# A change to a kernel

A Trainium2 kernel in raw Bass. Each change is traced through the code before it is run; then its result is given, and at the end why.

## The inputs

From the reference program:

~~~python
D_MODEL = 1024
BATCH = 1
SEQ = 1024
DEPTH = 1
MIX_WIDTH = D_MODEL
GDN_WIDTH = MIX_WIDTH // 2
GDN_HEAD_DIM = 64
GDN_HEADS = GDN_WIDTH // GDN_HEAD_DIM
GDN_CHUNK = 64
CONV_K = 5
SGU_WIDTH = MIX_WIDTH - GDN_WIDTH
SGU_GROUPS = 4
SGU_GROUP_DIM = SGU_WIDTH // SGU_GROUPS
SGU_CHUNK = 128
FF_DIM = 4 * D_MODEL
EPS = 1e-6
SPLIT_SIZES = (GDN_WIDTH, GDN_WIDTH, GDN_WIDTH, GDN_WIDTH,
               GDN_HEADS, GDN_HEADS, GDN_HEADS, GDN_HEADS,
               SGU_WIDTH, SGU_WIDTH)
SPLIT_POINTS = tuple(int(s) for s in np.cumsum(SPLIT_SIZES)[:-1])
IN_COLS = sum(SPLIT_SIZES)
_first_inputs = first_inputs
_narrow_inputs = first_inputs
CHUNK = 64
SSM_WIDTH = D_MODEL // 2
SSM_GROUP = 16
SSM_GROUPS = SSM_WIDTH // SSM_GROUP
SSM_STATE = 64
CONV_WIDTH = D_MODEL // 2
CONV_K_2 = 3
FFN_HIDDEN = ((8 * D_MODEL // 3 + 255) // 256) * 256
IN_COLS_2 = SSM_WIDTH + 3 * CONV_WIDTH + 2 * D_MODEL
ALPHA = (2.0 * DEPTH) ** 0.25
BETA = (8.0 * DEPTH) ** -0.25
def setup_inputs(seed=0):
    out = dict(first_inputs(seed))
    for name, value in second_inputs(seed + 1).items():
        if name != "x":
            out[name + "_2"] = value
    return out
def setup_inputs(seed=0):
    import zlib
    import numpy as np
    out = dict(_drawn_inputs(seed))
    spreads = {}
    factors = {'glu_b_2': 2.921}
    for name, (base, spread) in spreads.items():
        noise = np.random.default_rng([zlib.crc32(name.encode()), seed]).standard_normal(out[name].shape)
        drawn = base * np.exp(spread * noise) if base else spread * noise
        out[name] = __import__('jax').numpy.asarray(drawn.astype(out[name].dtype))
    for name, factor in factors.items():
        out[name] = (out[name] * factor).astype(out[name].dtype)
    return out
~~~

## The kernel

This version passes the check below. Parts that the changes do not touch are left out, as marked.

~~~python
from contextlib import ExitStack
import numpy as np
# ... lines 3 to 8 stand in the diff
P = 128
SEQ = 1024
D = 1024
NT = SEQ // P
KT = D // P
BANKS = 8
# ... lines 15 to 18 left out
FF = 4096
# ... lines 20 to 31 left out
F2_ROUNDS = F2 // 256
# ... lines 33 to 38 left out
LEVELS = 7
MASKS = 2 * LEVELS + 4
# ... lines 41 to 61 left out
G_MIXT = G_GDN + NT * GDN_ROUND
G_WOUT = G_MIXT + 8
G_NORM2 = G_WOUT + 16
G_FF = G_NORM2 + 16
FF_ROUND = 24
FF_ROUNDS = FF // 512
# ... lines 68 to 77 left out
G_WO = G_MRG + MRG_ROUNDS * MRG_ROUND
G_LN1 = G_WO + 16
G_F2 = G_LN1 + 16
F2_ROUND = 24
def build(nc, A, out, consts):
    with ExitStack() as ctx:
# ... lines 84 to 89 stand in the diff
            size = int(np.prod(shape))
            assert at + size <= WORDS
            v = sb[0:parts, at:at + size]
            if len(shape) == 2:
                v = v.rearrange("p (a b) -> p a b", b=shape[1])
# ... lines 95 to 100 stand in the diff
        ring = [area(AT_W, 8, 512), area(AT_W + 4096, 8, 512)]
        ring_wide = [area(AT_W, 4, 1024), area(AT_W + 4096, 4, 1024)]
        masks = area(AT_CONST, MASKS, P)
        ident, ones = masks[:, 2 * LEVELS + 2, :], masks[:, 2 * LEVELS + 3, :]
        at = AT_CONST + MASKS * P
        gain = area(at, D)
        shift = area(at + D, D)
        at += 2 * D
        ssum = area(at, NT)
        rstd = area(at + 8, NT)
        mean = area(at + 16, NT)
# ... lines 112 to 162 left out
        gd = AT_H
        KTr = area(gd, HEADS, P, parts=HD)
        QTr = area(gd + 1024, HEADS, P, parts=HD)
        QdT = area(gd + 2048, HEADS, P, parts=HD)
# ... lines 167 to 174 stand in the diff
        YA = area(AT_WORK + 4096, WT, SEQ)
        M = area(AT_WORK + 8192, KT, SEQ)
        gT = area(AT_WORK + 8192, WT, SEQ)
        T2 = AT_WORK + 16384
        zp = [area(T2 + 1280 * b, 10 * P) for b in range(2)]
# ... lines 180 to 187 stand in the diff
        taps2 = area(at2 + 32, WT, 3)
        bias_now = area(at2 + 44, 2, 2)
# ... lines 190 to 247 left out
        full = [sem(f"full{b}") for b in range(BANKS)]
        drained = [sem(f"drained{b}") for b in range(BANKS)]
        consts_in = sem("consts_in")
        x_in = sem("x_in")
        slab_in = [sem(f"slab_in{b}") for b in range(2)]
# ... lines 253 to 281 left out
        gdn_step = sem("gdn_step")
        gdn_over = sem("gdn_over")
# ... lines 284 to 289 stand in the diff
            g = start + k
            use = g // BANKS
            return g % BANKS, (use if i is None else i * (per // BANKS) + use)
        def wait_full(eng, start, k, i=None, per=0):
            b, use = where(start, k, i, per)
            eng.wait_ge(full[b], use + 1)
            return b
        def wait_drained(eng, start, k, i=None, per=0):
            b, use = where(start, k, i, per)
            eng.wait_ge(drained[b], use + 1)
        def wait_bank(eng, start, k, i=None, per=0):
            b, use = where(start, k, i, per)
# ... lines 302 to 307 stand in the diff
        last_f2 = G_F2 + (F2_ROUNDS - 1) * F2_ROUND
        w_in, w_out, w_ff1, w_ff2 = A["w_in"], A["w_out"], A["w_ff1"], A["w_ff2"]
# ... lines 310 to 319 left out
        def _(sp):
            xv = A["x"].rearrange("(p j) d -> p j d", j=NT)
            for h in range(2):
                sp.dma_start(X[:, 4 * h:4 * h + 4, :], xv[:, 4 * h:4 * h + 4, :]).then_inc(x_in, 16)
            sp.dma_start(gain, A["norm_mix"].partition_broadcast(P)).then_inc(gain_in, 16)
            sp.dma_start(masks, consts).then_inc(consts_in, 16)
            sp.dma_start(conv_taps, A["conv_wT"].rearrange("(t p) k -> p t k", p=P)).then_inc(consts_in, 16)
            sp.dma_start(sgu_vg, A["sgu_v_norm"].partition_broadcast(P)).then_inc(consts_in, 16)
            sp.dma_start(sgu_og, A["sgu_out_norm"].partition_broadcast(P)).then_inc(consts_in, 16)
            sp.dma_start(sgu_bt, A["sgu_bT"]).then_inc(consts_in, 16)
            sp.dma_start(gdn_gain, A["gdn_norm"].partition_broadcast(P)).then_inc(consts_in, 16)
            sp.dma_start(dt_row[:, 0:8], A["dt_bias_fwd"].partition_broadcast(P)).then_inc(consts_in, 16)
            sp.dma_start(dt_row[:, 8:16], A["dt_bias_bwd"].partition_broadcast(P)).then_inc(consts_in, 16)
            sp.dma_start(alog_row[:, 0:8], A["a_log_fwd"].partition_broadcast(P)).then_inc(consts_in, 16)
            sp.dma_start(alog_row[:, 8:16], A["a_log_bwd"].partition_broadcast(P)).then_inc(consts_in, 16)
            sp.dma_start(wgate, w_in[:, 4 * GW:4 * GW + 32].rearrange("(k p) n -> p k n", p=P)).then_inc(wgate_in, 16)
            for n, c0 in enumerate(slab_cols):
                if n >= 2:
                    wait_full(sp, *slab_last[n - 2])
                sp.dma_start(ring[n % 2], w_in[:, c0:c0 + 512].rearrange("(k p) n -> p k n", p=P)
                             ).then_inc(slab_in[n % 2], 16)
                if n == 4:
                    wait_drained(sp, G_QKV, 47)
                    sp.dma_start(sgu_w, A["sgu_wT"].rearrange("g s t -> s g t")).then_inc(sguw_in, 16)
# ... lines 344 to 346 left out
            for h in range(2):
                sp.dma_start(ring[h], w_out[:, 512 * h:512 * h + 512].rearrange("(k p) n -> p k n", p=P)
# ... lines 349 to 361 stand in the diff
            wi2 = A["w_in_2"].rearrange("(k p) n -> p k n", p=P)
            wait_full(sp, last_ff, 7)
            sp.dma_start(ring[0], wi2[:, :, 0:512]).then_inc(slab_in[0], 16)
# ... lines 365 to 372 stand in the diff
            for dst, name in ((b_re, "b_re"), (b_im, "b_im"), (c_re, "c_re"), (c_im, "c_im")):
                sp.dma_start(dst, A[name]).then_inc(ssm_in, 16)
            sp.dma_start(iota, A["counts"].partition_broadcast(SSM_P)).then_inc(ssm_in, 16)
            sp.dma_start(d_row, A["ssm_d"].partition_broadcast(P)).then_inc(ssm_in, 16)
            sp.dma_start(u_row, A["b_in"].rearrange("(a n) -> a n", a=1)[0, 0:W2].partition_broadcast(P)).then_inc(ssm_in, 16)
            sp.wait_ge(norm_rows, 24)
            sp.dma_start(gain, A["ln1_g"].partition_broadcast(P)).then_inc(gain_in, 16)
            sp.dma_start(shift, A["ln1_b"].partition_broadcast(P)).then_inc(gain_in, 16)
# ... lines 381 to 386 left out
            sp.dma_start(ring[0], wi2[:, :, 1024:1536]).then_inc(slab_in[0], 16)
            wait_full(sp, G_HCB, 7)
            sp.dma_start(ring[1], wi2[:, :, 1536:2048]).then_inc(slab_in[1], 16)
            wait_full(sp, G_HCB, 15)
            sp.dma_start(ring[0][:, 0:4, :], A["glu_w"].rearrange("(k p) n -> p k n", p=P)).then_inc(slab_in[0], 16)
            wsv = A["w_ssm_out"].rearrange("(k p) (n c) -> p k n c", p=P, c=4)
            wcv = A["w_conv_out"].rearrange("(k p) (n c) -> p k n c", p=P, c=4)
            with sp.Fori(0, MRG_ROUNDS) as i:
                wait_full(sp, G_MRG - MRG_ROUND, 13, i, MRG_ROUND)
                sp.dma_start(ring[1][:, :, 0:256], wi2[:, :, bass.ds(i * 256 + 2048, 256)]).then_inc(slab_in[1], 16)
                sp.dma_start(ring[1][:, :, 256:512], wi2[:, :, bass.ds(i * 256 + 3072, 256)]).then_inc(slab_in[1], 16)
                wait_full(sp, G_MRG - MRG_ROUND, 15, i, MRG_ROUND)
                sp.dma_start(ring[0][:, 0:4, 0:256].rearrange("p k (n c) -> p k n c", c=4), wsv[:, :, bass.ds(i * 64, 64), :]).then_inc(slab_in[0], 16)
                sp.dma_start(ring[0][:, 0:4, 256:512].rearrange("p k (n c) -> p k n c", c=4), wcv[:, :, bass.ds(i * 64, 64), :]).then_inc(slab_in[0], 16)
            wov = A["w_o"].rearrange("(k p) n -> p k n", p=P)
            last_mrg = G_MRG + (MRG_ROUNDS - 1) * MRG_ROUND
            wait_full(sp, last_mrg, 13)
            sp.dma_start(ring[1], wov[:, :, 0:512]).then_inc(slab_in[1], 16)
            wait_full(sp, last_mrg, 15)
# ... lines 406 to 418 stand in the diff
            ov = out.rearrange("(p j) d -> p j d", j=NT)
            for j in range(NT):
                sp.wait_ge(ln_rows, 8 + j + 1)
                sp.dma_start(ov[:, j, :], X[:, j, :]).then_inc(out_done, 16)
            sp.wait_ge(out_done, 16 * NT)
        @block.tensor
        def _(pe):
            def turn(dst, src):
                return nc.tensor.transpose(dst, src, ident)
            def rows_to_features(start, src):
                for j in range(NT):
                    pe.wait_ge(norm_rows, norm_base[0] + j + 1)
                    for h in range(2):
# ... lines 432 to 435 left out
                        mm.then_inc(full[b], 1)
# ... lines 437 to 497 left out
            with pe.Fori(0, NT) as i:
                for d in range(2):
# ... lines 500 to 517 left out
                    for n in range(2):
                        for h in range(2):
                            b = bank(3 + 2 * n + h)
                            for q in range(4):
                                at = 8 * n + 4 * h + q
# ... lines 523 to 602 left out
            for t in range(NT):
# ... lines 604 to 607 left out
                mm.then_inc(full[b], 1)
            for t in range(NT):
                wait_drained(pe, G_MIXT, t)
            for n in range(2):
                pe.wait_ge(slab_in[n], 16 * 4)
                row_tiles(n, G_WOUT, 8 * n, src=mixT)
# ... lines 614 to 639 stand in the diff
            def product(start, k0, out_ap, terms, i=None, per=0):
                b = wait_bank(pe, start, k0, i, per)
# ... lines 642 to 648 stand in the diff
                def bank(k):
                    return wait_bank(pe, G_SSM, k, i, SSM_ROUND)
                pe.wait_ge(ssm_w, i + 1)
                for n, src in enumerate((wt_re, wt_im)):
# ... lines 653 to 656 left out
                    mm.then_inc(full[b], 1)
# ... lines 658 to 663 left out
                mm.then_inc(full[b], 1)
# ... lines 665 to 668 left out
                mm.then_inc(full[b], 1)
                for n, wl in enumerate((wl_re, wl_im)):
# ... lines 671 to 676 left out
                    mm.then_inc(full[b], 1)
                pe.wait_ge(toep_in, i * 16 * SUB + 16 * SUB + 16)
                pe.wait_ge(ssm_state, i + 1)
                for n in range(2):
                    b = bank(6 + n)
                    for q in range(2):
                        g = 2 * n + q
                        o = ps[:, b, q * P:(q + 1) * P]
                        nc.tensor.matmul(o, uT[:, g, :], toep[:, g, :], start=True, stop=False)
                        nc.tensor.matmul(o, d_re[:, g, :], v_re[:, g, SSM_C:SSM_C + P], start=False, stop=False)
# ... lines 687 to 693 stand in the diff
                b = wait_bank(pe, G_YT, j)
# ... lines 695 to 701 stand in the diff
                feature_tile(0, ft, G_GLU, 2 * ft, kts=4, src=gT)
# ... lines 703 to 710 stand in the diff
                        k0 = 4 * (2 * ft + h)
                        ca = slice(ft * P, ft * P + P)
                        cb = slice(256 + ft * P, 256 + ft * P + P)
                        for n, (slot, cols, src, kts) in enumerate(((1, ca, H, 8), (1, cb, H, 8),
                                                                    (0, ca, YA, 4), (0, cb, BZ, 4))):
                            product(G_MRG, k0 + n, lambda b: ps[:, b, :],
                                    [(ring[slot][:, k, cols], src[:, k, hc]) for k in range(kts)], i, MRG_ROUND)
            for k in range(3, 16, 4):
# ... lines 719 to 725 stand in the diff
                    pe.wait_ge(ln_rows, j + 1)
                    for h in range(2):
                        b = wait_bank(pe, start, 2 * j + h)
                        for q in range(4):
                            k = 4 * h + q
                            mm = turn(ps[:, b, q * P:(q + 1) * P], X[:, j, k * P:(k + 1) * P])
                        mm.then_inc(full[b], 1)
# ... lines 733 to 755 stand in the diff
            def then(ins):
# ... lines 757 to 766 stand in the diff
                asked[0] += 1
                act.wait_ge(root_ask, asked[0])
                nc.scalar.activation(rs_root[:, 0:n], rs_arg[:, 0:n], ACT.Sqrt).then_inc(root_done, 1)
            def copy_features(start, dst_of):
                for j in range(NT):
                    for h in range(2):
                        b = wait_full(act, start, 2 * j + h)
                        nc.scalar.copy(dst_of(j, h), ps[:, b, :].rearrange("p (k c) -> p k c", c=P)
                                       ).then_inc(drained[b], 1)
            def natural(j, h):
                return H[:, 4 * h:4 * h + 4, :].rearrange("p k (c j) -> p k c j", j=8)[:, :, :, j]
            def strided(j, h):
                return H[:, 4 * h:4 * h + 4, j * P:(j + 1) * P]
            square_sums(X, lambda j: act.wait_ge(x_in, 32))
# ... lines 781 to 783 left out
            for ct in range(13):
                if ct < 12:
                    if ct >= 2:
                        act.wait_ge(conv_done, ct - 1)
                    for h in range(2):
                        b = wait_full(act, G_QKV, dense_at(ct) + h)
                        nc.scalar.copy(raw[ct % 2][:, 2 + 512 * h:514 + 512 * h], ps[:, b, :]).then_inc(drained[b], 1)
# ... lines 791 to 814 left out
            with act.Fori(0, NT) as i:
                for d in range(2):
# ... lines 817 to 841 left out
                    def drain(k, dst):
# ... lines 843 to 857 left out
            for t in range(NT):
                b = wait_full(act, G_MIXT, t)
                nc.scalar.copy(mixT[:, 0:4, :].rearrange("p k (j c) -> p k j c", j=8)[:, :, :, 16 * t:16 * t + 16],
                               ps[:, b, :].rearrange("p (k c j) -> p k j c", c=16, j=8)).then_inc(drained[b], 1)
            def after_wout(j):
# ... lines 863 to 882 stand in the diff
            nc.scalar.activation(s_sin, s_th, ACT.Sin)
            nc.scalar.activation(s_half, s_th, ACT.Sin, scale=0.5).then_inc(ssm_sin, 1)
            with act.Fori(0, SSM_ROUNDS) as i:
                def drain(k, dst, parts, width):
                    b = wait_full(act, G_SSM, k, i, SSM_ROUND)
                    nc.scalar.copy(dst, ps[0:parts, b, 0:GE * width].rearrange("p (k c) -> p k c", c=width)
# ... lines 889 to 898 left out
            for k in range(8):
                b = wait_full(act, G_HCB, k)
                nc.scalar.activation(BZ[:, k // 2, 512 * (k % 2):512 * (k % 2) + 512], ps[:, b, :], ACT.Identity,
                                     bias=bias_col[:, k // 2:k // 2 + 1]).then_inc(drained[b], 1)
# ... lines 903 to 912 left out
            with act.Fori(0, MRG_ROUNDS) as i:
                wait_drained(act, G_MRG - MRG_ROUND, 13, i, MRG_ROUND)
                nc.scalar.copy(bias_now[:, 0, :], bias_col[:, bass.ds(i * 2 + 12, 2)])
                nc.scalar.copy(bias_now[:, 1, :], bias_col[:, bass.ds(i * 2 + 20, 2)]).then_inc(bias_set, 1)
                act.wait_ge(bias_set, i + 1)
                for ft in range(2):
                    for h in range(2):
                        k0 = 4 * (2 * ft + h)
                        r = 2 * ft + h
                        act.wait_ge(merged_rows, i * 4 + r + 7)
                        for n in range(2):
                            b = wait_full(act, G_MRG, k0 + n, i, MRG_ROUND)
                            nc.scalar.activation(sig[2 * (r % 2) + n], ps[:, b, :], ACT.Sigmoid,
# ... lines 926 to 939 stand in the diff
                act.wait_ge(ln_mean2, count)
                for j in range(NT):
                    nc.scalar.activation(xn[:, j, :], X[:, j, :], ACT.Identity, bias=ssum[:, j:j + 1],
                                         scale=rs_y[:, j:j + 1]).then_inc(ln_scaled, 1)
            def after_wo(j):
                if j == 0:
# ... lines 946 to 958 stand in the diff
            layer_sums(after_f2, 2)
        @block.vector
        def _(dve):
# ... lines 962 to 978 left out
            def rms_rows(src, dst, count):
                dve.wait_ge(gain_in, 16 * count)
                dve.wait_ge(norm_sums, count * NT)
# ... lines 982 to 1185 left out
            for h in range(2):
                for t in range(NT):
                    b = wait_full(dve, G_WOUT, 8 * h + t)
                    V.tensor_tensor(X[:, t, 512 * h:512 * h + 512], xin[:, t, 512 * h:512 * h + 512], ps[:, b, :],
                                    ALU.add).then_inc(drained[b], 1)
            for t in range(NT):
# ... lines 1192 to 1203 stand in the diff
            dve.wait_ge(ssm_in, 16 * 10)
            mul, add, sub = ALU.mult, ALU.add, ALU.subtract
# ... lines 1206 to 1247 left out
            def power_rows(first, count, by):
                lo, hi = slice(1, 1 + count), slice(first, first + count)
# ... lines 1250 to 1446 left out
            def layer_rows(count):
                dve.wait_ge(ln_sum, count * NT)
                V.tensor_scalar(mean, ssum, -1.0 / D, None, mul).then_inc(ln_mean, 1)
                dve.wait_ge(ln_sq, count * NT)
                V.tensor_scalar(rs_arg[:, 0:NT], rstd, 1.0 / D, LN_EPS, mul, add).then_inc(root_ask, 1)
                inverse_root(NT)
                V.tensor_tensor(ssum, mean, rs_y[:, 0:NT], mul).then_inc(ln_mean2, 1)
                dve.wait_ge(gain_in, 16 * (3 + 2 * count))
                for j in range(NT):
                    dve.wait_ge(ln_scaled, (count - 1) * NT + j + 1)
                    then(V.tensor_tensor(X[:, j, :], xn[:, j, :], gain, mul))
                    V.tensor_tensor(X[:, j, :], X[:, j, :], shift, add).then_inc(ln_rows, 1)
            layer_rows(1)
            dve.wait_ge(ln_rows, 8)
            for j in range(NT):
# ... lines 1462 to 1478 stand in the diff
GDN_OWN = 12
SSM_OWN = 35
PI_IN = 3.1415925
def kernel(**inputs):
# ... lines 1483 to 1513 left out
    A = {n: nc.dram_tensor(f"in_{n}", a.shape, _mybir.dt.from_np(a.dtype), kind="ExternalInput").ap()
# ... lines 1515 to 1519 left out
~~~

## The check

Each version is built for the chip and then run in the instruction-level simulator with its race detector on. The run must end, and the outputs must be finite and agree with the reference within bounds. A version can fail by a data race, a semaphore race, a deadlock, NaN or inf, wrong values, a read of memory that it has not written, or a refusal by the build. The simulator fills memory that was never written with NaN and refuses most reads of bytes that still belong to an earlier tile. The race detector takes semaphore waits and drains, with what follows from them, as order. Queue order serves between TensorE's matmuls and transposes, except in the row-tile case below; on another engine it does not order a compute instruction's write after an earlier compute instruction's read, whatever the distance. It also counts as data races, when nothing orders them, two engines on one PSUM bank and 32-partition quadrant, reads included; two matmuls from different row tiles of one tiling mode into one bank and quadrant; and two Pool instructions in which different Q7 cores both read or both write the same 16 partitions, the cores being counted from each operand's start partition. A wait on an engine's compute instruction covers its earlier compute instructions. Most reads of SBUF or PSUM bytes last written under another tensor's name are refused, padding included.

## Change 1, to the kernel above

~~~diff
--- before.py
+++ after.py
@@ -3,6 +3,7 @@
 import concourse.bass as bass
 from concourse import mybir
 F32 = mybir.dt.float32
+F32R = mybir.dt.float32r
 ALU = mybir.AluOpType
 ACT = mybir.ActivationFunctionType
 AX_X = mybir.AxisListType.X
@@ -84,6 +85,7 @@
         def sem(name):
             return ctx.enter_context(nc.semaphore(name))
         WORDS = 52736
+        arena = (nc.sbuf_base + 31) // 32 * 32
         sb = ctx.enter_context(nc.sbuf_tensor("sb", [P, WORDS], F32))
         ps = ctx.enter_context(nc.psum_tensor("ps", [P, BANKS, 512], F32))
         def area(at, *shape, parts=P):
@@ -95,6 +97,12 @@
             elif len(shape) == 3:
                 v = v.rearrange("p (a b c) -> p a b c", b=shape[1], c=shape[2])
             return v
+        def split_area(name, at, *shape):
+            assert at + int(np.prod(shape)) <= WORDS
+            return nc.alloc_sbuf_tensor_at(name, [P, *shape], F32R, offset=arena + 4 * at)
+        def plain_area(name, at, *shape):
+            assert at + int(np.prod(shape)) <= WORDS
+            return nc.alloc_sbuf_tensor_at(name, [P, *shape], F32, offset=arena + 4 * at).ap()
         AT_X, AT_H, AT_W, AT_WORK, AT_CONST = 0, 8192, 16384, 24576, 46336
         X = area(AT_X, NT, D)
         H = area(AT_H, KT, SEQ)
@@ -167,8 +175,12 @@
         wT = area(gd + 3072, HEADS, P, parts=HD)
         mixT = H
         xin = area(AT_WORK, NT, D)
-        ffT = area(AT_WORK, 4, SEQ)
-        fft = [area(AT_WORK + 4096 + 512 * b, 512) for b in range(2)]
+        Hs = [split_area(f"H_{n}", AT_H + 8192 * q, KT, SEQ) for q, n in enumerate(("hi", "lo"))]
+        ffs = [split_area(f"ff_{n}", AT_WORK + 4096 * q, 4, SEQ) for q, n in enumerate(("hi", "lo"))]
+        ws = [[split_area(f"w{b}_{n}", AT_WORK + 8192 + 4096 * b + 2048 * q, 2048) for q, n in enumerate(("hi", "lo"))]
+              for b in range(2)]
+        wraw = [plain_area(f"wraw{b}", AT_WORK + 16384 + 2048 * b, 2048) for b in range(2)]
+        fft = [plain_area(f"fft{b}", AT_WORK + 20480 + 512 * b, 512) for b in range(2)]
         xn = area(AT_WORK + 8192, NT, D)
         BZ = area(AT_WORK, WT, SEQ)
         U = area(AT_WORK + 4096, NT, W2)
@@ -180,8 +192,12 @@
         d_row = area(T2 + 2560, W2)
         u_row = area(T2 + 3072, W2)
         sig = [area(T2 + 512 * b, 512) for b in range(4)]
-        hid = area(AT_WORK, 2, SEQ)
-        hg = [area(AT_WORK + 4096 + 512 * b, 512) for b in range(2)]
+        hids = [split_area(f"hid_{n}", AT_WORK + 2048 * q, 2, SEQ) for q, n in enumerate(("hi", "lo"))]
+        ws2 = [[split_area(f"v{b}_{n}", AT_WORK + 4096 + 4096 * b + 2048 * q, 2048) for q, n in enumerate(("hi", "lo"))]
+               for b in range(3)]
+        wraw2 = [plain_area(f"vraw{b}", AT_WORK + 16384 + 2048 * b, 2048) for b in range(3)]
+        hg = [plain_area(f"hg{b}", AT_WORK + 16384 + 6144 + 512 * b, 512) for b in range(2)]
+        assert AT_WORK + 16384 + 6144 + 1024 <= AT_CONST + 2 * LEVELS * P
         at2 = AT_CONST
         bias_col = area(at2, 28)
         glu_col = area(at2 + 28, WT)
@@ -284,6 +300,17 @@
         mix_rows = sem("mix_rows")
         xin_in = sem("xin_in")
         relu_done = sem("relu_done")
+        square_done = sem("square_done")
+        raw_in = [sem(f"raw_in{b}") for b in range(2)]
+        raw2_in = [sem(f"raw2_in{b}") for b in range(3)]
+        w_hi = sem("w_hi")
+        w_lo = sem("w_lo")
+        v_hi = sem("v_hi")
+        v_lo = sem("v_lo")
+        feat_hi = sem("feat_hi")
+        ff_hi = sem("ff_hi")
+        hid_f = sem("hid_f")
+        hid_hi = sem("hid_hi")
         out_done = sem("out_done")
         block = ctx.enter_context(nc.Block())
         def where(start, k, i=None, per=0):
@@ -302,6 +329,21 @@
             if i is not None or use > 0:
                 eng.wait_ge(drained[b], use)
             return b
+        HI_LO = ((0, 0), (0, 1), (1, 0))
+        FF_SLAB_END = (3, 7, 15, 23)
+        def ff_slab_done(eng, q, i):
+            start = G_FF if q >= 0 else G_FF - FF_ROUND
+            if isinstance(i, int):
+                if q >= 0 or i > 0:
+                    wait_full(eng, start + i * FF_ROUND, FF_SLAB_END[q])
+            else:
+                wait_full(eng, start, FF_SLAB_END[q], i, FF_ROUND)
+        def at_round(start, i, per):
+            return (start + i * per, {}) if isinstance(i, int) else (start, dict(i=i, per=per))
+        def rounds(eng, count, body):
+            with eng.Fori(0, count - 1) as i:
+                body(i, False)
+            body(count - 1, True)
         def strided_view(hview):
             return hview.rearrange("p k (c j) -> p k c j", j=8)
         last_mrg = G_MRG + (MRG_ROUNDS - 1) * MRG_ROUND
@@ -349,13 +391,30 @@
                              ).then_inc(slab_in[h], 16)
             wait_full(sp, G_NORM1, 15)
             sp.dma_start(gain, A["norm_ffn"].partition_broadcast(P)).then_inc(gain_in, 16)
-            w1v = w_ff1.rearrange("(k p) n -> p k n", p=P)
-            with sp.Fori(0, FF_ROUNDS) as i:
-                wait_full(sp, G_FF - FF_ROUND, 7, i, FF_ROUND)
-                sp.dma_start(ring[0], w1v[:, :, bass.ds(i * 512, 512)]).then_inc(slab_in[0], 16)
-                wait_full(sp, G_FF - FF_ROUND, 23, i, FF_ROUND)
-                sp.dma_start(ring_wide[1], w_ff2.rearrange("(r k p) n -> p r k n", k=4, p=P)[:, bass.ds(i, 1), :, :]
-                             ).then_inc(slab_in[1], 16)
+            w1v = w_ff1.rearrange("(k p) (r n) -> p k r n", p=P, n=256)
+            w2v = w_ff2.rearrange("(r k p) n -> p r k n", k=4, p=P)
+            def ff_load(q, i):
+                row = bass.ds(i, 1)
+                dst = wraw[q % 2]
+                if q < 2:
+                    src = w1v[:, :, bass.ds(i * 2 + q, 1), :]
+                    dst = dst.rearrange("p (k n) -> p k n", n=256)
+                else:
+                    src = w2v[:, row, :, 512 * (q - 2):512 * (q - 2) + 512]
+                    dst = dst.rearrange("p (k n) -> p k n", n=512)
+                sp.dma_start(dst, src).then_inc(raw_in[q % 2], 16)
+            def ff_loads(i, last):
+                for q in range(4):
+                    if isinstance(i, int) or q > -1:
+                        sp.wait_ge(w_lo, i * 4 + q + 1)
+                    if q < 2:
+                        ff_load(q + 2, i)
+                    elif not last:
+                        ff_load(q - 2, i + 1)
+            wait_full(sp, G_WOUT, 15)
+            ff_load(0, 0)
+            ff_load(1, 0)
+            rounds(sp, FF_ROUNDS, ff_loads)
             wait_full(sp, G_NORM2, 15)
             sp.dma_start(gain, A["norm_final"].partition_broadcast(P)).then_inc(gain_in, 16)
             last_ff = G_FF + (FF_ROUNDS - 1) * FF_ROUND
@@ -365,8 +424,8 @@
             sp.dma_start(bias_col, A["bias_col"]).then_inc(b2_in, 16)
             sp.dma_start(glu_col, A["glu_col"]).then_inc(b2_in, 16)
             sp.dma_start(taps2, A["conv_taps_2"].rearrange("p (t k) -> p t k", k=3)).then_inc(b2_in, 16)
+            sp.dma_start(ring[1], wi2[:, :, 512:1024]).then_inc(slab_in[1], 16)
             wait_full(sp, last_ff, 23)
-            sp.dma_start(ring[1], wi2[:, :, 512:1024]).then_inc(slab_in[1], 16)
             sp.dma_start(s_lr, A["lam_re"]).then_inc(ssm_in, 16)
             sp.dma_start(s_li, A["lam_im"]).then_inc(ssm_in, 16)
             sp.dma_start(s_x, A["log_dt"].partition_broadcast(SSM_P)).then_inc(ssm_in, 16)
@@ -406,13 +465,27 @@
             sp.dma_start(ring[0], wov[:, :, 512:1024]).then_inc(slab_in[0], 16)
             wgv = A["w_gate"].rearrange("(k p) n -> p k n", p=P)
             wuv = A["w_up"].rearrange("(k p) n -> p k n", p=P)
+            wgv = A["w_gate"].rearrange("(k p) (r n) -> p k r n", p=P, n=P)
+            wuv = A["w_up"].rearrange("(k p) (r n) -> p k r n", p=P, n=P)
             wdv = A["w_down"].rearrange("(r k p) n -> p r k n", k=2, p=P)
-            with sp.Fori(0, F2_ROUNDS) as i:
-                wait_full(sp, G_F2 - F2_ROUND, 7, i, F2_ROUND)
-                sp.dma_start(ring[1][:, :, 0:256], wgv[:, :, bass.ds(i * 256, 256)]).then_inc(slab_in[1], 16)
-                sp.dma_start(ring[1][:, :, 256:512], wuv[:, :, bass.ds(i * 256, 256)]).then_inc(slab_in[1], 16)
-                wait_full(sp, G_F2 - F2_ROUND, 23, i, F2_ROUND)
-                sp.dma_start(ring_wide[0][:, 0:2, :], wdv[:, bass.ds(i, 1), :, :]).then_inc(slab_in[0], 16)
+            def f2_load(q, i):
+                if q < 2:
+                    dst = wraw2[q].rearrange("p (k n) -> p k n", n=256)
+                    for n, src in enumerate((wgv, wuv)):
+                        sp.dma_start(dst[:, :, P * n:P * n + P], src[:, :, bass.ds(i * 2 + q, 1), :]
+                                     ).then_inc(raw2_in[q], 16)
+                else:
+                    sp.dma_start(wraw2[2].rearrange("p (k n) -> p k n", n=D), wdv[:, bass.ds(i, 1), :, :]
+                                 ).then_inc(raw2_in[2], 16)
+            def f2_loads(i, last):
+                for q in range(3):
+                    sp.wait_ge(v_lo, i * 3 + q + 1)
+                    if not last:
+                        f2_load(q, i + 1)
+            wait_drained(sp, G_LN1, 15)
+            for q in range(3):
+                f2_load(q, 0)
+            rounds(sp, F2_ROUNDS, f2_loads)
             sp.wait_ge(ln_rows, 8)
             sp.dma_start(gain, A["ln2_g"].partition_broadcast(P)).then_inc(gain_in, 16)
             sp.dma_start(shift, A["ln2_b"].partition_broadcast(P)).then_inc(gain_in, 16)
@@ -614,26 +687,33 @@
             rows_to_features(G_NORM2, xn)
             for k in range(8, 16):
                 wait_drained(pe, G_NORM2, k)
-            with pe.Fori(0, FF_ROUNDS) as i:
-                pe.wait_ge(slab_in[0], i * 16 + 16 * 5)
+            def split_product(out_ap, stationary, moving, kts):
+                for k in range(kts):
+                    for n, (a, c) in enumerate(HI_LO):
+                        mm = nc.tensor.matmul(out_ap, stationary(a, k), moving(c, k), start=(k == 0 and n == 0),
+                                              stop=(k == kts - 1 and n == 2))
+                return mm
+            def ff_round(i, last):
+                start, at = at_round(G_FF, i, FF_ROUND)
                 for ft in range(4):
-                    for h in range(2):
-                        b = wait_bank(pe, G_FF, 2 * ft + h, i, FF_ROUND)
-                        for k in range(KT):
-                            mm = nc.tensor.matmul(ps[:, b, :], ring[0][:, k, ft * P:(ft + 1) * P],
-                                                  H[:, k, h * 512:h * 512 + 512], start=(k == 0), stop=(k == KT - 1))
-                        mm.then_inc(full[b], 1)
-                pe.wait_ge(slab_in[1], i * 16 + 16 * 5)
+                    if ft % 2 == 0:
+                        pe.wait_ge(w_lo, i * 4 + ft // 2 + 1)
+                    wv = [w.ap().rearrange("p (k n) -> p k n", n=256) for w in ws[ft // 2]]
+                    for h in range(2):
+                        b = wait_bank(pe, start, 2 * ft + h, **at)
+                        cols = slice((ft % 2) * P, (ft % 2) * P + P)
+                        split_product(ps[:, b, :], lambda a, k: wv[a][:, k, cols],
+                                      lambda a, k: Hs[a][:, k, h * 512:h * 512 + 512], KT).then_inc(full[b], 1)
                 for k in range(8):
-                    wait_drained(pe, G_FF, k, i, FF_ROUND)
-                for t in range(NT):
-                    for h in range(2):
-                        b = wait_bank(pe, G_FF, 8 + 2 * t + h, i, FF_ROUND)
-                        for k in range(4):
-                            mm = nc.tensor.matmul(ps[:, b, :], ffT[:, k, t * P:(t + 1) * P],
-                                                  ring_wide[1][:, k, h * 512:h * 512 + 512],
-                                                  start=(k == 0), stop=(k == 3))
-                        mm.then_inc(full[b], 1)
+                    wait_drained(pe, start, k, **at)
+                for h in range(2):
+                    pe.wait_ge(w_lo, i * 4 + 2 + h + 1)
+                    wv = [w.ap().rearrange("p (k n) -> p k n", n=512) for w in ws[h]]
+                    for t in range(NT):
+                        b = wait_bank(pe, start, 8 + 8 * h + t, **at)
+                        split_product(ps[:, b, :], lambda a, k: ffs[a][:, k, t * P:(t + 1) * P],
+                                      lambda a, k: wv[a][:, k, :], 4).then_inc(full[b], 1)
+            rounds(pe, FF_ROUNDS, ff_round)
             rows_to_features(G_NORM3, X)
             for k in range(8, 16):
                 wait_drained(pe, G_NORM3, k)
@@ -642,7 +722,7 @@
                 for n, (lhs, rhs) in enumerate(terms):
                     mm = nc.tensor.matmul(out_ap(b), lhs, rhs, start=(n == 0), stop=(n == len(terms) - 1))
                 mm.then_inc(full[b], 1)
-            pe.wait_ge(slab_in[0], 16 * 13)
+            pe.wait_ge(slab_in[0], 16 * 5)
             row_tiles(0, G_U, 0)
             pe.wait_ge(ssm_pre, 1)
             with pe.Fori(0, SSM_ROUNDS) as i:
@@ -687,7 +767,7 @@
                         mm = nc.tensor.matmul(o, d_im[:, g, :], v_im[:, g, SSM_C:SSM_C + P], start=False, stop=True)
                     mm.then_inc(full[b], 1)
             for n, slot in enumerate((1, 0, 1)):
-                pe.wait_ge(slab_in[slot], 16 * (13 + (n + 1) // 2))
+                pe.wait_ge(slab_in[slot], 16 * (5 + (n + 1) // 2))
                 for ft in range(4):
                     feature_tile(slot, ft, G_HCB, 8 * n + 2 * ft)
             for j in range(NT):
@@ -695,7 +775,7 @@
                 for q in range(4):
                     mm = turn(ps[:, b, q * P:(q + 1) * P], U[:, j, q * P:(q + 1) * P])
                 mm.then_inc(full[b], 1)
-            pe.wait_ge(slab_in[0], 16 * 15)
+            pe.wait_ge(slab_in[0], 16 * 7)
             for j in range(NT):
                 wait_drained(pe, G_YT, j)
             for ft in range(4):
@@ -703,8 +783,8 @@
             for k in range(8):
                 wait_drained(pe, G_GLU, k)
             with pe.Fori(0, MRG_ROUNDS) as i:
-                pe.wait_ge(slab_in[1], i * 32 + 16 * 16)
-                pe.wait_ge(slab_in[0], i * 32 + 16 * 17)
+                pe.wait_ge(slab_in[1], i * 32 + 16 * 8)
+                pe.wait_ge(slab_in[0], i * 32 + 16 * 9)
                 for ft in range(2):
                     for h in range(2):
                         hc = slice(512 * h, 512 * h + 512)
@@ -719,7 +799,7 @@
                 wait_drained(pe, last_mrg, k)
             pe.wait_ge(merged_rows, 8 + 4 * MRG_ROUNDS)
             for n, slot in enumerate((1, 0)):
-                pe.wait_ge(slab_in[slot], 16 * (23 if slot == 1 else 24))
+                pe.wait_ge(slab_in[slot], 16 * (15 if slot == 1 else 16))
                 row_tiles(slot, G_WO, 8 * n, src=M)
             def ln_rows_to_features(start):
                 for j in range(NT):
@@ -733,23 +813,26 @@
             ln_rows_to_features(G_LN1)
             for k in range(8, 16):
                 wait_drained(pe, G_LN1, k)
-            with pe.Fori(0, F2_ROUNDS) as i:
-                pe.wait_ge(slab_in[1], i * 32 + 16 * 25)
+            def f2_round(i, last):
+                start, at = at_round(G_F2, i, F2_ROUND)
                 for ft in range(2):
-                    for h in range(2):
-                        hc = slice(512 * h, 512 * h + 512)
+                    pe.wait_ge(v_lo, i * 3 + ft + 1)
+                    wv = [w.ap().rearrange("p (k n) -> p k n", n=256) for w in ws2[ft]]
+                    for h in range(2):
                         for n in range(2):
-                            cols = slice(256 * n + ft * P, 256 * n + ft * P + P)
-                            product(G_F2, 4 * ft + 2 * h + n, lambda b: ps[:, b, :],
-                                    [(ring[1][:, k, cols], H[:, k, hc]) for k in range(KT)], i, F2_ROUND)
-                pe.wait_ge(slab_in[0], i * 16 + 16 * 25)
+                            b = wait_bank(pe, start, 4 * ft + 2 * h + n, **at)
+                            split_product(ps[:, b, :], lambda a, k: wv[a][:, k, P * n:P * n + P],
+                                          lambda a, k: Hs[a][:, k, 512 * h:512 * h + 512], KT).then_inc(full[b], 1)
+                pe.wait_ge(v_lo, i * 3 + 3)
                 for k in range(1, 8, 2):
-                    wait_drained(pe, G_F2, k, i, F2_ROUND)
+                    wait_drained(pe, start, k, **at)
+                wv = [w.ap().rearrange("p (k n) -> p k n", n=D) for w in ws2[2]]
                 for t in range(NT):
                     for h in range(2):
-                        product(G_F2, 8 + 2 * t + h, lambda b: ps[:, b, :],
-                                [(hid[:, k, t * P:(t + 1) * P], ring_wide[0][:, k, 512 * h:512 * h + 512])
-                                 for k in range(2)], i, F2_ROUND)
+                        b = wait_bank(pe, start, 8 + 2 * t + h, **at)
+                        split_product(ps[:, b, :], lambda a, k: hids[a][:, k, t * P:(t + 1) * P],
+                                      lambda a, k: wv[a][:, k, 512 * h:512 * h + 512], 2).then_inc(full[b], 1)
+            rounds(pe, F2_ROUNDS, f2_round)
         @block.scalar
         def _(act):
             steps = [0]
@@ -757,10 +840,11 @@
                 ins.then_inc(act_step, 1)
                 steps[0] += 1
                 act.wait_ge(act_step, steps[0])
-            def square_sums(src, waits):
+            def square_sums(src, waits, junk=None):
+                junk = xn if junk is None else junk
                 for j in range(NT):
                     waits(j)
-                    nc.scalar.activation(xn[:, j, :], src[:, j, :], ACT.Square,
+                    nc.scalar.activation(junk[:, j, :], src[:, j, :], ACT.Square,
                                          accum_out=ssum[:, j:j + 1]).then_inc(norm_sums, 1)
             asked = [0]
             def root(n):
@@ -863,20 +947,43 @@
                 wait_drained(act, G_WOUT, 8 + j)
             square_sums(X, after_wout)
             root(NT)
-            copy_features(G_NORM2, strided)
-            with act.Fori(0, FF_ROUNDS) as i:
+            def round_features(start, count):
+                for j in range(NT):
+                    for h in range(2):
+                        b = wait_full(act, start, 2 * j + h)
+                        nc.scalar.copy(Hs[0][:, 4 * h:4 * h + 4, j * P:(j + 1) * P],
+                                       ps[:, b, :].rearrange("p (k c) -> p k c", c=P)).then_inc(feat_hi, 1)
+            def round_slab(q, i):
+                act.wait_ge(raw_in[q % 2], i * 32 + 16 * (q // 2 + 1))
+                ff_slab_done(act, q - 2, i)
+                nc.scalar.copy(ws[q % 2][0].ap(), wraw[q % 2]).then_inc(w_hi, 1)
+            round_features(G_NORM2, 0)
+            round_slab(0, 0)
+            def ff_round(i, last):
+                start, at = at_round(G_FF, i, FF_ROUND)
                 for k in range(8):
-                    b = wait_full(act, G_FF, k, i, FF_ROUND)
-                    if k >= 2:
-                        pass
+                    b = wait_full(act, start, k, **at)
+                    if isinstance(i, int) or k >= 2:
+                        wait_drained(act, start, k - 2, **at)
+                    else:
+                        wait_drained(act, start - FF_ROUND, 6 + k, **at)
                     nc.scalar.activation(fft[k % 2], ps[:, b, :], ACT.Relu).then_inc(relu_done, 1)
                     act.wait_ge(relu_done, i * 8 + k + 1)
-                    nc.scalar.activation(ffT[:, k // 2, (k % 2) * 512:(k % 2) * 512 + 512], fft[k % 2],
-                                         ACT.Square).then_inc(drained[b], 1)
+                    nc.scalar.activation(fft[k % 2], fft[k % 2], ACT.Square).then_inc(square_done, 1)
+                    if k in (0, 4):
+                        round_slab(1 + k // 4, i)
+                for h in range(2):
+                    wait_full(act, start, 8 + 8 * h, **at)
+                    if h == 0:
+                        round_slab(3, i)
+                    elif not last:
+                        round_slab(0, i + 1)
+            rounds(act, FF_ROUNDS, ff_round)
+            last_ff = G_FF + (FF_ROUNDS - 1) * FF_ROUND
             def after_ff(j):
                 for h in range(2):
-                    wait_drained(act, G_FF + (FF_ROUNDS - 1) * FF_ROUND, 8 + 2 * j + h)
-            square_sums(X, after_ff)
+                    wait_drained(act, last_ff, 8 + 8 * h + j)
+            square_sums(X, after_ff, junk=area(AT_H, NT, D))
             root(NT)
             copy_features(G_NORM3, strided)
             act.wait_ge(ssm_angle, 1)
@@ -926,14 +1033,15 @@
                                                  bias=bias_now[:, n, ft:ft + 1]
                                                  ).then_inc(drained[b], 1)
             def layer_sums(waits, count):
+                junk = area(AT_H, NT, D)
                 for j in range(NT):
                     waits(j)
-                    nc.scalar.activation(xn[:, j, :], X[:, j, :], ACT.Copy, accum_out=ssum[:, j:j + 1]
+                    nc.scalar.activation(junk[:, j, :], X[:, j, :], ACT.Copy, accum_out=ssum[:, j:j + 1]
                                          ).then_inc(ln_sum, 1)
                 act.wait_ge(ln_mean, count)
                 act.wait_ge(ln_sum, count * NT)
                 for j in range(NT):
-                    nc.scalar.activation(xn[:, j, :], X[:, j, :], ACT.Square, bias=mean[:, j:j + 1],
+                    nc.scalar.activation(junk[:, j, :], X[:, j, :], ACT.Square, bias=mean[:, j:j + 1],
                                          accum_out=rstd[:, j:j + 1]).then_inc(ln_sq, 1)
                 root(NT)
                 act.wait_ge(ln_sq, count * NT)
@@ -946,13 +1054,30 @@
                     for t in range(NT):
                         wait_drained(act, G_WO, 8 + t)
             layer_sums(after_wo, 1)
-            copy_features(G_LN1, strided)
-            with act.Fori(0, F2_ROUNDS) as i:
+            round_features(G_LN1, 1)
+            def round_slab2(q, i, waited=True):
+                act.wait_ge(raw2_in[q], i * (32 if q < 2 else 16) + (32 if q < 2 else 16))
+                nc.scalar.copy(ws2[q][0].ap(), wraw2[q]).then_inc(v_hi, 1)
+            for q in range(3):
+                round_slab2(q, 0)
+            def f2_round(i, last):
+                start, at = at_round(G_F2, i, F2_ROUND)
                 for q in range(4):
-                    b = wait_full(act, G_F2, 2 * q, i, F2_ROUND)
+                    b = wait_full(act, start, 2 * q, **at)
                     if q >= 2:
-                        wait_drained(act, G_F2, 2 * q - 3, i, F2_ROUND)
+                        wait_drained(act, start, 2 * q - 3, **at)
+                    else:
+                        wait_drained(act, start - F2_ROUND, 5 + 2 * q, **at)
                     nc.scalar.activation(hg[q % 2], ps[:, b, :], ACT.Silu).then_inc(drained[b], 1)
+                    act.wait_ge(hid_f, i * 4 + q + 1)
+                    nc.scalar.copy(hids[0][:, q // 2, 512 * (q % 2):512 * (q % 2) + 512], hg[q % 2]).then_inc(hid_hi, 1)
+                if not last:
+                    for q in range(3):
+                        wait_full(act, start, (3, 7, 23)[q], **at)
+                        if q == 2:
+                            pass
+                        round_slab2(q, i + 1)
+            rounds(act, F2_ROUNDS, f2_round)
             def after_f2(j):
                 for h in range(2):
                     wait_drained(act, last_f2, 8 + 2 * j + h)
@@ -1192,12 +1317,41 @@
                 for h in range(2):
                     wait_drained(dve, G_WOUT, 8 * h + t)
             rms_rows(X, xn, 2)
-            with dve.Fori(0, FF_ROUNDS) as i:
-                for t in range(NT):
-                    for h in range(2):
-                        b = wait_full(dve, G_FF, 8 + 2 * t + h, i, FF_ROUND)
+            def rest_features(start, count):
+                for j in range(NT):
+                    for h in range(2):
+                        dve.wait_ge(feat_hi, 16 * count + 2 * j + h + 1)
+                        b = wait_full(dve, start, 2 * j + h)
+                        part = (slice(None), slice(4 * h, 4 * h + 4), slice(j * P, (j + 1) * P))
+                        V.tensor_tensor(Hs[1][part], ps[:, b, :].rearrange("p (k c) -> p k c", c=P),
+                                        Hs[0][part].bitcast(F32), ALU.subtract).then_inc(drained[b], 1)
+            def rest_slab(q, i):
+                dve.wait_ge(w_hi, i * 4 + q + 1)
+                V.tensor_tensor(ws[q % 2][1].ap(), wraw[q % 2], ws[q % 2][0].ap().bitcast(F32), ALU.subtract
+                                ).then_inc(w_lo, 1)
+            rest_features(G_NORM2, 0)
+            rest_slab(0, 0)
+            def ff_round(i, last):
+                start, at = at_round(G_FF, i, FF_ROUND)
+                for k in range(8):
+                    dve.wait_ge(square_done, i * 8 + k + 1)
+                    part = (slice(None), k // 2, slice((k % 2) * 512, (k % 2) * 512 + 512))
+                    V.tensor_copy(ffs[0][part], fft[k % 2]).then_inc(ff_hi, 1)
+                    dve.wait_ge(ff_hi, i * 8 + k + 1)
+                    V.tensor_tensor(ffs[1][part], fft[k % 2], ffs[0][part].bitcast(F32), ALU.subtract
+                                    ).then_inc(drained[where(start, k)[0]], 1)
+                    if k in (0, 4):
+                        rest_slab(1 + k // 4, i)
+                for h in range(2):
+                    for t in range(NT):
+                        b = wait_full(dve, start, 8 + 8 * h + t, **at)
                         xs = X[:, t, 512 * h:512 * h + 512]
                         V.tensor_tensor(xs, xs, ps[:, b, :], ALU.add).then_inc(drained[b], 1)
+                        if t == 0 and h == 0:
+                            rest_slab(3, i)
+                        elif t == 0 and not last:
+                            rest_slab(0, i + 1)
+            rounds(dve, FF_ROUNDS, ff_round)
             for k in range(8, 24):
                 wait_drained(dve, G_FF + (FF_ROUNDS - 1) * FF_ROUND, k)
             rms_rows(X, X, 3)
@@ -1462,17 +1616,32 @@
                 wait_full(dve, G_LN1, 2 * j + 1)
                 ins = V.tensor_scalar(X[:, j, :], X[:, j, :], ALPHA, None, mul)
             then(ins)
-            with dve.Fori(0, F2_ROUNDS) as i:
+            rest_features(G_LN1, 1)
+            def rest_slab2(q, i):
+                dve.wait_ge(v_hi, i * 3 + q + 1)
+                V.tensor_tensor(ws2[q][1].ap(), wraw2[q], ws2[q][0].ap().bitcast(F32), sub).then_inc(v_lo, 1)
+            for q in range(3):
+                rest_slab2(q, 0)
+            def f2_round(i, last):
+                start, at = at_round(G_F2, i, F2_ROUND)
                 for q in range(4):
-                    wait_drained(dve, G_F2, 2 * q, i, F2_ROUND)
-                    b = wait_full(dve, G_F2, 2 * q + 1, i, F2_ROUND)
-                    V.tensor_tensor(hid[:, q // 2, 512 * (q % 2):512 * (q % 2) + 512], hg[q % 2], ps[:, b, :], mul
-                                    ).then_inc(drained[b], 1)
+                    wait_drained(dve, start, 2 * q, **at)
+                    b = wait_full(dve, start, 2 * q + 1, **at)
+                    V.tensor_tensor(hg[q % 2], hg[q % 2], ps[:, b, :], mul).then_inc(hid_f, 1)
+                    dve.wait_ge(hid_hi, i * 4 + q + 1)
+                    part = (slice(None), q // 2, slice(512 * (q % 2), 512 * (q % 2) + 512))
+                    V.tensor_tensor(hids[1][part], hg[q % 2], hids[0][part].bitcast(F32), sub).then_inc(drained[b], 1)
                 for t in range(NT):
-                    for h in range(2):
-                        b = wait_full(dve, G_F2, 8 + 2 * t + h, i, F2_ROUND)
+                    if not last and t == 1:
+                        for q in range(2):
+                            rest_slab2(q, i + 1)
+                    for h in range(2):
+                        b = wait_full(dve, start, 8 + 2 * t + h, **at)
                         xs = X[:, t, 512 * h:512 * h + 512]
                         V.tensor_tensor(xs, xs, ps[:, b, :], add).then_inc(drained[b], 1)
+                if not last:
+                    rest_slab2(2, i + 1)
+            rounds(dve, F2_ROUNDS, f2_round)
             for k in range(8, 24):
                 wait_drained(dve, last_f2, k)
             layer_rows(2)
~~~

### Trace

1. The diff in order.
 - Header and areas: `F32R`, `arena`, `split_area`, `plain_area`. New names: `Hs` at words 8192 and 16384 (over `H` and `ring`), `ffs`, `ws`, `wraw`, `fft` over AT_WORK, and `hids`, `ws2`, `wraw2`, `hg` over AT_WORK up to AT_CONST+1792.
 - Semaphores: `square_done`, `raw_in`, `raw2_in`, `w_hi`, `w_lo`, `v_hi`, `v_lo`, `feat_hi`, `ff_hi`, `hid_f`, `hid_hi`. Helpers: `ff_slab_done`, `at_round`, `rounds`.
 - SP: weights go to raw buffers, the `ring[1]` load of `wi2` 512:1024 moves up, and FF and F2 loads are paced by `w_lo` and `v_lo`.
 - PE: three-product split matmuls; FF phase two runs `h` outer (k = 8+8h+t); `slab_in` constants are lowered.
 - ACT: `junk` at AT_H, and `round_features`, `round_slab`, `round_slab2` write the hi parts.
 - DVE: `rest_features`, `rest_slab`, `rest_slab2` write the lo parts; several `drained` increments move from ACT to DVE.

2. Space and names. `hg` ends at 24576+16384+6144+1024 = 48128, and AT_CONST+14*128 = 48128, so the assert holds with equality. `ident` is mask 16, at 46336+2048 = 48384, so it survives. `H_lo` ends at 24576 = AT_WORK. Each split tensor is written under its own name before PE reads it: `H_hi` by `round_features`, `H_lo` by `rest_features`, `ws` by `round_slab` and `rest_slab`. `zp` now shares bytes with `wraw`; the lines that fill `zp` are left out, so nothing is concluded there.

3. Slab counts. Four loads per slot precede FF (the old first wait was 16*5). Afterwards `ring[0]` gets load 5 for U and `ring[1]` load 5. HCB waits 5, 6, 6; GLU waits 7 on slot 0. MRG's first waits are 8 and 9. After four MRG rounds the counts are 14 and 15, so WO waits 15 and 16. All agree. The early `ring[1]` load follows full of k=7 in the last FF round, the last read of `Hs`, and PE matmuls complete in order, as the Trainium skill's TensorE page states.

4. FF, rounds 0, 3, 7. Do slab waits match? ACT copies slab 0 of round 0 up front, then slab 1 at k=0, slab 2 at k=4, slab 3 after full of k=8, the next slab 0 after full of k=16. DVE follows in that order, so `w_lo` reaches 4i+1, 4i+2, 4i+3, 4i+4; round 3 waits 13 to 16 and round 7 waits 29 to 32. `ff_slab_done(q-2)` gives ends 15 and 23 of the earlier round for q = 0, 1 and 3 and 7 of this one for q = 2, 3: exactly the previous users of `ws[q%2]`. `raw_in` reaches i*32+16, then i*32+32, with the next load issued only after `w_lo`. This chain closes.

5. FF staging. ACT overwrites `fft[k%2]` after drained of k-2, incremented by the DVE subtract that last reads it. In the unrolled round 7, k=0 waits for `start-2`, which is round 6's k=22: later on DVE than the needed k=6, so it covers it. DVE's `ffs` writes come after `square_done`, which follows a PE result of the new round, so the earlier reads of `ffs` are over. PE reads `ffs` after drained 0..7.

6. F2. PE waits `v_lo` 3i+1, 3i+2, 3i+3; DVE makes slabs 0 and 1 at t=1 and slab 2 at the end. ACT releases them after full 3, 7, 23, the ends of their uses. `hg` is overwritten after drained 2q-3, or 5+2q of the earlier round. ACT waits `hid_f`, DVE waits `hid_hi`, then DVE writes the lo part and increments. The loop body itself has no cycle.

7. Feature drains. The old G_LN1 path was `copy_features(G_LN1, strided)`, with `.then_inc(drained[b], 1)` on ACT. The new `round_features(G_LN1, 1)` increments only `feat_hi`. The matching `drained` increment is now in DVE's `rest_features`. Is that increment reachable when PE needs it?
 For G_NORM2, `rest_features(G_NORM2, 0)` stands right after `rms_rows(X, xn, 2)`. PE fills k=0..7, DVE drains them as ACT signals, and k=8..15 follow. This one closes.

8. G_LN1 on DVE. After `layer_rows(1)` and `dve.wait_ge(ln_rows, 8)` comes `for j in range(NT):` with `wait_full(dve, G_LN1, 2 * j + 1)` and the ALPHA scaling of `X[:, j, :]`, then `then(ins)`, and only then `rest_features(G_LN1, 1)`.
 PE's `ln_rows_to_features` calls `wait_bank(pe, start, 2 * j + h)`, which waits `drained[b] >= use`. There are eight banks and 16 fills. By hand:
 - j=0..3: PE fills k=0..7; these need drains only from earlier stages. DVE's waits for k=1, 3, 5, 7 pass.
 - j=4, h=0: k=8 reuses the bank of k=0 and needs its drain. Who increments it? `rest_features` at j=0, h=0, later in DVE program order. ACT's `round_features` gives `feat_hi` = 17..24 for k=0..7 but no `drained`.
 - DVE at j=4 waits full of k=9, which PE issues after k=8.
 PE therefore waits for DVE's drain of k=0, and DVE waits for PE's k=9.

9. Could another increment release `drained[b]`? `drained[b]` counts one per bank use, and the printed stages between G_WO and G_F2 add none besides `rest_features`. ACT then blocks at full of k=8 in `round_features`, and SP at `wait_drained(sp, G_LN1, 15)`. No engine can move. The old ACT drain did not depend on the ALPHA loop, so that loop was harmless before.

10. Weighing. The cycle at G_LN1 holds on every schedule and involves only printed lines. The FF stage before it traced clean in order and counts; the `zp` overlap is the only open place, resting on unseen lines. Expected outcome: the run stops with PE at k=8 of G_LN1 and DVE waiting for k=9, a deadlock.

Verdict before the run: it deadlocks (chance of passing: 3 in 100).

### Result

The version deadlocked.

~~~text
DeadlockException: Deadlock detected!
simulate(): machine quiescent with 36 timeline(s) still parked — deadlock:
  core 0 I-252: parked on SemWait { wait: SyncWait { sync_type: semaphore, id: 135, ant_name: Some("drained0"), wait_mode: sem_ge_imm, wait_value: Some(183), wait_reg: None }, receive_overhead_ns: 0 }
  core 0 I-4043: parked on SemWait { wait: SyncWait { sync_type: semaphore, id: 136, ant_name: Some("drained1"), wait_mode: sem_ge_imm, wait_value: Some(181), wait_reg: None }, receive_overhead_ns: 29 }
  core 0 I-5751: parked on SemWait { wait: SyncWait { sync_type: semaphore, id: 128, ant_name: Some("full1"), wait_mode: sem_ge_imm, wait_value: Some(182), wait_reg: None }, receive_overhead_ns: 8 }
[cut]
~~~

## Trying a fix

Step 8 found it. The cut message fits G_LN1 if that start is one past a bank multiple: PE waits `drained1` >= 181 for k=8, ACT waits `full1` >= 182 for k=8, SP waits `drained0` >= 183 for k=15. `rest_features` must drain before the ALPHA loop; that loop must still follow the transposes.

~~~diff
--- before.py
+++ after.py
@@ -1613,9 +1613,9 @@
             layer_rows(1)
             dve.wait_ge(ln_rows, 8)
+            rest_features(G_LN1, 1)
             for j in range(NT):
                 wait_full(dve, G_LN1, 2 * j + 1)
                 ins = V.tensor_scalar(X[:, j, :], X[:, j, :], ALPHA, None, mul)
             then(ins)
-            rest_features(G_LN1, 1)
             def rest_slab2(q, i):
                 dve.wait_ge(v_hi, i * 3 + q + 1)
~~~

`rest_features` reads only PSUM and `Hs`, so it can drain each bank while PE fills k=8..15. The ALPHA loop keeps its `wait_full` on every odd k and still ends before F2 adds to `X`. No count or space changes. The remaining risk is the F2 stage, which the deadlock hid: its `v_lo`, `hid_f` and `hid_hi` chains and `raw2_in` counts close by recount, but overlaps with left-out areas are unseen. A pass is likely. Chance of passing: 86 in 100.

The patched version passed the check.

The run confirms that draining before the ALPHA loop breaks the cycle at `G_LN1`, and that the F2 stage and the unseen overlaps also satisfy the check; the patched version was not run on a chip. The patch cures the fault and keeps all of the change. It gives up the overlap of the ALPHA scaling with PE's transposes. The alignment of `G_LN1` rests on left-out lines; the match with the printed wait values needs it, but the cycle does not, since k=8 reuses the bank of k=0 at any alignment.

## Why change 1 failed

The rule comes from the code: a wait needs an increment that is not behind it. Here the increment that frees a bank must not stand, in its engine's program order, behind a wait on a fill that needs that bank. Change 1 moved the increments of `G_LN1` into `rest_features(G_LN1, 1)`, which stands after DVE's ALPHA loop. At j=4 that loop waits for fill k=9, which PE issues after k=8, and k=8 waits for the drain of k=0.

Before change 1, ACT's `copy_features(G_LN1, strided)` drained the banks independently of DVE's ALPHA loop. A chip would hang too: the waits cannot be satisfied, a cause of hangs that the Trainium skill's page on debugging hangs lists.

The trace in hindsight. The verdict before the run was right, and steps 7 to 9 decided it. Recounted, the 16 fills over eight banks, `feat_hi` 17..24 and the blocked ACT and SP waits all hold. The `zp` doubt in steps 2 and 10 rested on left-out lines; the patched version keeps that overlap, and the check accepts it. Step 9's count covers printed lines, and the stopped run agrees with it.

To carry over. When a change moves the increment that frees a PSUM bank to another engine, check that this engine's program order reaches it before any wait on a fill that cannot come until that bank is free, counting fills against banks. Waits on fills that the free banks still allow, such as k=1 to k=7 here, do no harm.
